# A change to a kernel

A Trainium2 kernel in raw Bass. Each change is traced through the code before it is run; then its result is given, and at the end why.

## The inputs

From the reference program:

~~~python
D_MODEL = 1024
BATCH = 1
SEQ = 256
DEPTH = 2
NORM_EPS = 1e-6
GLA_HEADS = 4
GLA_DV = D_MODEL // 8
GLA_DK = GLA_DV // 2
GLA_LOWRANK = 16
GLA_TAU = 16.0
GLA_CHUNK = 64
NSA_HEADS = 8
NSA_KV_GROUPS = 2
NSA_HEAD_DIM = D_MODEL // 16
CMP_BLOCK = 32
CMP_STRIDE = 16
CMP_HIDDEN = 4 * NSA_HEAD_DIM
SEL_BLOCK = 64
N_SELECT = 8
WINDOW = 512
Q_BLOCK = 128
D_INNER = 2 * D_MODEL
SSM_HEAD_DIM = 64
SSM_HEADS = D_INNER // SSM_HEAD_DIM
SSM_GROUPS = 4
SSM_STATE = 128
CONV_K = 4
SSM_CHUNK = 64
CONV_CH = D_INNER + 2 * SSM_GROUPS * SSM_STATE
FFN_DENSE = ((8 * D_MODEL // 3 + 127) // 128) * 128
N_EXPERTS = 8
TOP_K = 2
FFN_EXPERT = 7 * D_MODEL // 2
N_EVEN = (DEPTH + 1) // 2
N_ODD = DEPTH // 2
HYB_SPLITS = (GLA_HEADS * GLA_DK, GLA_HEADS * GLA_DK, GLA_HEADS * GLA_DV, GLA_LOWRANK, GLA_HEADS * GLA_DV,
              NSA_HEADS * NSA_HEAD_DIM, 6 * NSA_KV_GROUPS * NSA_HEAD_DIM, 3 * NSA_HEADS)
HYB_IN = sum(HYB_SPLITS)
SSM_SPLITS = (D_INNER, CONV_CH, SSM_HEADS)
def setup_inputs(seed=0):
    out = dict(first_inputs(seed))
    for name, value in second_inputs(seed + 1).items():
        if name != "x":
            out[name + "_2"] = value
    return out
def setup_inputs(seed=0):
    import zlib
    import numpy as np
    out = dict(_drawn_inputs(seed))
    spreads = {}
    factors = {'gla_gk_bias': 5.784,
     'gla_out_norm': 2.71,
     'nsa_cmp_pe': 5.432,
     'dense_mod_b': 3.024,
     'ssm_conv_b': 5.208,
     'ssm_d': 3.36,
     'moe_mod_b': 2.785,
     'norm1_g_2': 3.643,
     'ev_conv_b_2': 8.0,
     'ev_ln_g_2': 7.684,
     'ev_ln_b_2': 8.0,
     'ev_lq1_2': 6.696,
     'ev_lk1_2': 8.0,
     'ev_lq2_2': 8.0,
     'ev_lk2_2': 8.0,
     'ev_subln_g_2': 6.443,
     'od_hy_short_b_2': 8.0,
     'od_hy_b1_2': 8.0,
     'od_hy_freq1_2': 8.0,
     'od_hy_b2_2': 8.0,
     'od_hy_freq2_2': 8.0,
     'od_dn_alog_f_2': 8.0,
     'od_dn_dtb_f_2': 6.907,
     'od_dn_dtb_b_2': 3.666,
     'od_dn_norm_g_2': 8.0}
    for name, (base, spread) in spreads.items():
        noise = np.random.default_rng([zlib.crc32(name.encode()), seed]).standard_normal(out[name].shape)
        drawn = base * np.exp(spread * noise) if base else spread * noise
        out[name] = jnp.asarray(drawn.astype(out[name].dtype))
    for name, factor in factors.items():
        out[name] = (out[name] * factor).astype(out[name].dtype)
    return out
~~~

## The kernel

This version passes the check below. Parts that the changes do not touch are left out, as marked.

~~~python
from contextlib import ExitStack
import concourse.bass as bass
from concourse import mybir
import numpy as np
F32 = mybir.dt.float32
F32R = mybir.dt.float32r
U32 = mybir.dt.uint32
I32 = mybir.dt.int32
ALU = mybir.AluOpType
ACT = mybir.ActivationFunctionType
AX = mybir.AxisListType
MUL, ADD, SUB, MAX, MIN = ALU.mult, ALU.add, ALU.subtract, ALU.max, ALU.min
# ... lines 13 to 55 left out
        self.ap, self.name, self.before = ap, name, before
class Counts:
    def __init__(self, nc, ctx, banks):
        self.nc, self.ctx, self.banks = nc, ctx, banks
# ... lines 60 to 63 left out
        self.turn, self.kept, self.held_by = 0, {}, [None] * len(self.banks)
    def sem(self, name):
        if name not in self.sems:
            self.sems[name] = self.ctx.enter_context(self.nc.semaphore("s_" + name))
        return self.sems[name]
    def take(self, *name, keep=False):
# ... lines 70 to 73 left out
        b = Bank(self.banks[i], name, self.held_by[i])
        self.held_by[i] = name
        self.bank_of[name] = self.banks[i]
# ... lines 77 to 82 stand in the diff
        return self.bank_of[name]
class Signals:
    def __init__(self, g, counts, who):
# ... lines 86 to 91 left out
    def wait_ge(self, *name):
        if not self.c.counting:
            self._wait(*self.c.value[name])
        return self
    def wait_emptied(self, bank):
        if not self.c.counting and bank.before is not None:
            for one in self.c.emptied[bank.before]:
                self._wait(*one)
        return self
    def own(self):
        if self.mine is not None:
            self._wait(*self.mine)
        return self.g
# ... lines 105 to 124 left out
    def wait_marks(self, name, of="TVA"):
# ... lines 126 to 129 left out
    def barrier(self, name, of="TVA"):
        if self.c.counting:
            self.c.ends[name, self.who] = self.mine
        else:
            for e in of:
                if e != self.who and self.c.ends[name, e] is not None:
                    self._wait(*self.c.ends[name, e])
def bc(ap, shape):
    return ap.broadcast_to(list(shape))
class Memory:
    def __init__(self, nc, ctx, n, size=ARENA, parts=()):
# ... lines 141 to 152 left out
MODS = (("hyb_mod", 16, 1), ("hyb_gate", 8, 1), ("dense_mod", 24, 1), ("ssm_mod", 24, 1), ("moe_mod", 24, 1), ("ada0", 48, 2), ("ada1", 48, 2))
class Background:
    def __init__(self, step):
        self.left, self.step, self.j = list(MODS), step, 0
    def go(self, n=1):
# ... lines 158 to 165 left out
    def finish(self, name):
        while any(m[0] == name for m in self.left):
            self.go()
# ... lines 169 to 194 left out
def schedule():
    order = []
    def load(name, n=1):
# ... lines 198 to 201 left out
    bg = Background(step)
# ... lines 203 to 205 left out
        bg.go(2 if u in (6, 7) else 1)
# ... lines 207 to 276 left out
    def take(self, allowed, tag, key):
        place = min(allowed, key=lambda x: (self.key[x], x))
        before = self.holds.get(place)
        self.key[place], self.holds[place] = key, tag
        self.count[place] = self.count.get(place, 0) + 1
        return place, self.count[place], before
def program(nc, W, CS, SM, XIN, OUT):
    with ExitStack() as ctx:
        def sb(name, shape, dt=F32):
            return ctx.enter_context(nc.sbuf_tensor(name, shape, dt))
# ... lines 287 to 291 left out
        XT = sb("XT", [128, 8, 512])
        HT = sb("HT", [128, 8, 512])
        SC = sb("SC", [128, 24])
        C1 = sb("C1", [128, 8])
        RN = sb("RN", [128, 512])
        RT = sb("RT", [128, 40])
        macc = sb("macc", [128, 2, 2, 256])
        MN = {n: (sb("M_" + n, [128, nt, c]), sb("N_" + n, [128, 2, 8, c])) for n, nt, c in MODS}
        banks = [ctx.enter_context(nc.psum_tensor(f"ps{i}", [128, 512], F32)) for i in range(8)]
        counts = Counts(nc, ctx, banks)
        landed = [ctx.enter_context(nc.semaphore(f"s_landed{i}")) for i in range(RING + MORE)]
        landed2 = [ctx.enter_context(nc.semaphore(f"s_landed2_{i}")) for i in range(MORE)]
        s_in = {n: ctx.enter_context(nc.semaphore("s_in_" + n)) for n in ("c", "cst", "cst2", "sml", "x", "ctx")}
# ... lines 305 to 309 left out
        def slot(name, n):
            return index[name][n]
# ... lines 312 to 327 left out
        def wait_slot(s, i):
            place, n, _ = where[i]
            s.g.wait_ge(landed[place], 16 * n)
# ... lines 331 to 338 left out
        def sm(name, a=0, b=None, p=(0, 128)):
            o, k = so[name]
            return sml[p[0]:p[1], o + a:o + (k if b is None else b)]
# ... lines 342 to 344 left out
        ident, ones, eps, one = cs("ident"), cs("ones"), cs("eps"), cs("ones", 0, 1)
        def mm(g, out, pairs, first=True, final=True, loose=False):
# ... lines 347 to 353 left out
        def proj(g, i, c0, n, out, a, b):
            return mm(g, out, [(by8(i)[:, k, c0:c0 + n], HT[:, k, a:b]) for k in range(8)])
# ... lines 356 to 367 left out
        def halves(name):
# ... lines 369 to 373 left out
        def mod_pe(g, s):
            bank = {}
            def step(name, slots, j):
                M = MN[name][0]
# ... lines 378 to 397 left out
        def mod_dve(g, s):
            def step(name, slots, j):
                M, N = MN[name]
# ... lines 401 to 434 left out
        def sums_pe(g, s, x, tiles, wait):
# ... lines 436 to 442 left out
        def table_act(g, s):
            g.activation(RT[:, 0:1], eps, ACT.Sqrt).then_inc(*s.done("table"))
        def root_act(g, s, x, at, n, rows):
            s.wait_ge(x + ".sums")
            g.activation(RT[:, at:at + n], counts.bank(x + ".sums")[:, 0:n], ACT.Sqrt, bias=eps, scale=1.0 / rows).then_inc(
                *s.done(x + ".root", empties=(x + ".sums",)))
        def rstd_dve(g, s, x, at, n):
            s.wait_ge(x + ".root")
            g.reciprocal(RT[:, at:at + n], RT[:, at:at + n]).then_inc(*s.done(x + ".rstd"))
        def spread_pe(g, s, x, at, n):
# ... lines 453 to 460 left out
        def norm_pe(g, s, x, halves=(0,)):
# ... lines 462 to 469 left out
        def squares_act(g, s, x, ready=None, h=0):
            c = slice(h * 256, h * 256 + 256)
            for k in range(8):
                if ready is not None:
                    ready(h, k)
                g.activation(HT[:, k, c], XT[:, k, c], ACT.Square).then_inc(*s.done("norm.sq", x, h, k))
        def norm_root_act(g, s, x, h=0):
            c = slice(h * 256, h * 256 + 256)
            s.wait_ge("norm.sum", x, h)
            g.activation(RN[:, c], counts.bank("norm", x, h)[:, 0:256], ACT.Sqrt, bias=eps, scale=1.0 / 1024).then_inc(
                *s.done("norm.root", x, h, empties=("norm", x, h)))
        def norm_act(g, s, x, ready=None, halves=(0,)):
            for h in halves:
                squares_act(g, s, x, ready, h)
                norm_root_act(g, s, x, h)
        def shift_act(g, s, x, M, shift_at, hi=None, halves=(0,)):
            for h in halves:
                c = slice(h * 256, h * 256 + 256)
                for k in range(8):
                    s.wait_ge("norm.x", x, k, h)
                    g.activation((HT if hi is None else hi)[:, k, c], HT[:, k, c], ACT.Identity, bias=M[:, shift_at + k, h:h + 1]).then_inc(
                        *s.done("norm.h", x, k, h))
        def norm_dve(g, s, x, dst, weight, pair=None, M=None, shift_at=0, halves=(0,), between=None):
# ... lines 493 to 508 left out
        def mod_weight(name, i):
            return lambda k, h: MN[name][1][:, i, k, h:h + 1]
        def norm_done(s, x, halves=(0,)):
            for h in halves:
                s.wait_ge("norm.h", x, 7, h)
# ... lines 514 to 522 left out
        def down_begin(x):
            return [counts.take(x, m, keep=True) for m in range(4)]
        def down_slot(g, s, x, name, i, n, acc, rhs, ready, load=True, free=True):
# ... lines 526 to 540 left out
        def down_end(x):
            for m in range(4):
                counts.drop(x, m)
        def down_pe(g, s, x, name, n, rhs, ready, bg=None, load=True, free=True, later=None, steps=None):
# ... lines 545 to 550 left out
        def residual_dve(g, s, x, ready, M, gate_at, c=0):
# ... lines 552 to 644 left out
        hy.X = m_.get(1024, "p (j m c) -> p j m c", j=2, m=16)
# ... lines 646 to 650 left out
        hy.sc = [[m_.get(1024 * (q + 1), "p (h k) -> p h k", h=8) for _ in range(2)] for q in range(2)]
        hy.scc = [m_.get(128, "p (h k) -> p h k", h=8) for _ in range(2)]
        hy.PTc = [m_.get(128) for _ in range(2)]
        hy.mx = [m_.get(24, "p (b h) -> p b h", b=3) for _ in range(2)]
        hy.su = [m_.get(24, "p (b h) -> p b h", b=3) for _ in range(2)]
        hy.PT = [m_.get(2048, "p (h x q) -> p h x q", h=8, x=2)]
# ... lines 657 to 666 left out
        hy.sq = hy.AT.rearrange("p x h c -> p (x h c)")
# ... lines 668 to 676 left out
            def begin(u):
                i = slot("hyb_in", u)
                b = counts.take("hy.in", u)
                s.wait_emptied(b)
                wait_slot(s, i)
                return i, b
            def rows(u):
                i, b = begin(u)
                for h in range(2):
                    ins = proj(g, i, h * 128, 128, b.ap[:, h * 256:h * 256 + 256], 0, 256)
                ins.then_inc(*s.done("hy.in", u, frees=(i,)))
            def tokens(u):
                i, b = begin(u)
                for x in range(2):
                    ins = proj_tm(g, i, 0, 256, b.ap[:, x * 256:x * 256 + 256], x * 128)
                ins.then_inc(*s.done("hy.in", u, frees=(i,)))
# ... lines 693 to 879 left out
            def tokens(u):
                s.wait_ge("hy.in", u)
                c = (u - HY_V) * 256
                copy(hy.vtm[:, :, c:c + 256], pair2(counts.bank("hy.in", u)), "hy.pr", u, empties=("hy.in", u))
# ... lines 884 to 888 left out
            def exps(qt, br):
                s.wait_ge("hy.mx", qt, br)
                for h in range(8):
                    g.activation(hy.sc[qt][br][:, h, :], hy.sc[qt][br][:, h, :], ACT.Exp, bias=hy.mx[qt][:, br, h:h + 1],
                                 accum_out=hy.su[qt][:, br, h:h + 1]).then_inc(*s.done("hy.ex", qt, br, h))
            def gate(u):
                s.wait_ge("hy.in", u)
                n = u - HY_R
                g.activation(hy.rT[:, 2 * n:2 * n + 2, :], pair2(counts.bank("hy.in", u)), ACT.Silu).then_inc(
                    *s.done("hy.pr", u, empties=("hy.in", u)))
# ... lines 899 to 1222 left out
        ma.sq = m_.get(8 * 256, "p (k t) -> p k t", k=8)
# ... lines 1224 to 1413 left out
        def mamba_dve(g, s, bg):
# ... lines 1415 to 1454 left out
            def gated(q):
# ... lines 1456 to 1458 left out
                R = counts.bank("ma.wide", q)[:, 0:256]
# ... lines 1460 to 1589 left out
        def experts_pe(g, s, p):
            acc = {}
# ... lines 1592 to 1605 left out
            def up(b):
# ... lines 1607 to 1632 left out
            def down(n):
# ... lines 1634 to 1639 left out
                rows = [mo.hid[(3 * n + t) // 4 % 4][:, :, group((3 * n + t) % 4)] for t in range(3)]
# ... lines 1641 to 1676 left out
        def experts_act(g, s, p):
# ... lines 1678 to 1688 left out
            def up(b):
                s.wait_ge(p + ".up", b, 1)
                if b >= 2:
                    s.wait_ge(p + ".hu", b - 2)
                g.activation(mo.sg[b % 2], counts.bank(p + ".gu", b)[:, 0:256], ACT.Silu).then_inc(*s.done(p + ".sg", b))
# ... lines 1694 to 1711 left out
        def experts_dve(g, s, p, key):
# ... lines 1713 to 1719 left out
            def up(b):
                s.wait_ge(p + ".sg", b)
                if b >= 2:
                    s.wait_ge(p + ".turn", b - 2)
                g.tensor_tensor(mo.hu[b % 2], mo.sg[b % 2], counts.bank(p + ".gu", b)[:, 256:512], MUL).then_inc(*s.done(p + ".hu", b, empties=(p + ".gu", b)))
# ... lines 1725 to 1762 left out
        def again(g, s, body):
# ... lines 1764 to 1766 left out
            with g.If(v > 0):
                body("mp", mo.keys[1])
                body("mq", mo.keys[2])
                s.barrier("mp.end", "TVA")
            s.seen, s.mine = seen, mine
        def moe_pe(g, s, bg):
# ... lines 1773 to 1781 stand in the diff
            s.barrier("mo.end")
            again(g, s, lambda p, key: experts_act(g, s, p))
        def moe_dve(g, s, bg):
            route_dve(g, s, bg)
            experts_dve(g, s, "mo", mo.keys[0])
            s.barrier("mo.end")
# ... lines 1788 to 1802 left out
        ev = Stage()
        m_ = memory(5)
        ev.R = m_.get(512)
        ev.U = m_.get(4 * 2 * 286)
        ev.Uv = ev.U.rearrange("p (m s t) -> p m s t", m=4, s=2)
        ev.C = m_.get(2048, "p (m t) -> p m t", m=4)
        ev.qT = m_.get(2048, "p (m t) -> p m t", m=4)
        ev.kT = m_.get(2048, "p (m t) -> p m t", m=4)
        ev.vt = m_.get(2048, "p (x c) -> p x c", x=4)
        ev.oD = m_.get(2048, "p (m t) -> p m t", m=4)
        ev.sgm = [m_.get(512) for _ in range(2)]
        ev.lam = m_.get(8)
        ev.lw = m_.get(128)
        ev.sc = [[m_.get(512) for _ in range(2)] for _ in range(3)]
        ev.PT = [m_.get(512) for _ in range(2)]
        ev.mx = m_.get(32)
        ev.su = m_.get(32)
        ev.sq = ev.U[:, 0:2048]
        ev.of = ev.oD.rearrange("p m t -> p (m t)")
# ... lines 1822 to 1841 stand in the diff
                        b = counts.take("ev.v", n, x // 2)
                        s.wait_emptied(b)
# ... lines 1844 to 1973 stand in the diff
                    u = ev.Uv[:, m, :, j:j + 256]
                    if j == 0:
                        g.tensor_scalar(c2, u, sm("ev_conv_w", m, m + 1), sm("ev_conv_b", m, m + 1), MUL, ADD).then_inc(*s.done("ev.tap", m, 0))
                    else:
                        s.wait_ge("ev.tap", m, j - 1)
# ... lines 1979 to 2013 stand in the diff
                    for m in range(2):
                        s.wait_ge("ev.s_ps", t, m)
                        g.tensor_reduce(ev.mx[:, 2 * t + m:2 * t + m + 1], counts.bank("ev.s", t, m)[:, 0:n], AX.X, MAX, negate=True).then_inc(
                            *s.done("ev.mx", t, m))
                if t >= 1:
                    i = t - 1
                    n = 512 if ev.idx[i][0] < 2 else 256
                    c = 2 * i
                    s.wait_ge("ev.ex", i, 1)
                    g.reciprocal(ev.su[:, c:c + 2], ev.su[:, c:c + 2]).then_inc(*s.done("ev.cmb", i, 0))
                    s.own().tensor_tensor(ev.su[:, c + 1:c + 2], ev.su[:, c + 1:c + 2], lam[:, 3:4], MUL).then_inc(*s.done("ev.cmb", i, 1))
# ... lines 2025 to 2035 stand in the diff
        ml = [Stage(), Stage()]
        for q_ in range(2):
# ... lines 2038 to 2052 left out
        def mlp_pe(g, s, q, bg):
# ... lines 2054 to 2057 left out
            for c in range(T // 256):
                hs = [x[:, :, c * 256:c * 256 + 256] for x in mlp_pairs(q)]
                for r in range(17):
# ... lines 2061 to 2073 left out
                    if r == 1:
                        acc = [counts.take(f"{p}.down{c}", k, keep=True) for k in range(4)]
# ... lines 2076 to 2086 left out
        def mlp_act(g, s, q):
            m, p, T = ml[q], f"m{q}", 512 - 256 * q
            ready, before = mlp_before(q)
# ... lines 2090 to 2143 left out
        od.qT = m_.get(1024, "p (m t) -> p m t", m=4)
        kv_ = m_.get(4096)
        od.kv = kv_.rearrange("p (m s t) -> p m s t", m=8, s=2)
        od.kT = od.kv[:, 0:4, :, :].rearrange("p m s t -> p m (s t)")
# ... lines 2148 to 2177 left out
        od.X, od.XI, od.Aw, od.Cw = [[late_[:, i + 1024 * d:i + 1024 * d + 1024] for d in range(2)] for i in (0, 2048, 4096, 6144)]
        od.X, od.XI, od.A1 = [[compact(x) for x in y] for y in (od.X, od.XI, od.Aw)]
# ... lines 2180 to 2183 left out
        od.S = [[kv_[:, 1024 * d + 512 * i:1024 * d + 512 * i + 512].rearrange("p (h v) -> p h v", h=4) for i in range(2)] for d in range(2)]
# ... lines 2185 to 2187 left out
        od.of = od.Lf[0]
        od.osq = late_[:, 2048:3072]
# ... lines 2190 to 2214 left out
        def odd_pe(g, s, bg):
# ... lines 2216 to 2292 left out
            def tokens(o):
# ... lines 2294 to 2515 left out
            def tokens(o):
                for x in range(2):
                    s.wait_ge("od.utm_ps", o, x)
                    g.activation(od.utm[:, x, :], counts.bank("od.utm", o, x)[:, :], ACT.Copy).then_inc(*s.done("od.utm", o, x, empties=("od.utm", o, x)))
# ... lines 2520 to 2641 left out
        def odd_dve(g, s, bg):
            slots, _, _, _, _, decay = hyena_slots()
            def conv(name, m, dst, src, weight, bias, taps):
# ... lines 2645 to 2904 left out
        def sync(g, s):
# ... lines 2906 to 2914 left out
            s.barrier("end")
            g.dma_start(OUT.rearrange("(k p) t -> p k t", p=128), XT[:, :, 0:256]).then_inc(s_out, 16)
            g.wait_ge(s_out, 16)
        def tensor(g, s):
            bg = mod_pe(g, s)
            hybrid_pe(g, s, bg)
            dense_pe(g, s, bg)
# ... lines 2922 to 2927 stand in the diff
            odd_pe(g, s, bg)
            mlp_pe(g, s, 1, bg)
            norm_pe(g, s, "fin1")
            s.barrier("end")
        def vector(g, s):
            bg = mod_dve(g, s)
            hybrid_dve(g, s, bg)
            dense_dve(g, s, bg)
# ... lines 2936 to 2941 stand in the diff
            odd_dve(g, s, bg)
            mlp_dve(g, s, 1, bg)
            final_dve(g, s, "fin1", sm("final_g"))
            s.barrier("end")
        def scalar(g, s):
            g.dma_start(C1[:, :], SM[:, 0:8]).then_inc(s_in["c"], 16)
            g.dma_start(cst[:, 0:EARLY], CS[:, 0:EARLY]).then_inc(s_in["cst"], 16)
            g.dma_start(XT[:, :, 0:256], XIN[0].rearrange("(k p) t -> p k t", p=128)).then_inc(s_in["x"], 16)
            g.dma_start(sml[:, :], SM).then_inc(s_in["sml"], 16)
            g.dma_start(cst[:, EARLY:ncst], CS[:, EARLY:ncst]).then_inc(s_in["cst2"], 16)
            g.wait_ge(s_in["c"], 16)
            g.activation(SC[:, 0:8], C1[:, :], ACT.Silu).then_inc(*s.done("silu", "first"))
            g.wait_ge(s_in["cst"], 16)
            g.wait_ge(s_in["x"], 16)
            norm_act(g, s, "hy")
            g.wait_ge(s_in["sml"], 16)
            g.activation(SC[:, 8:24], sm("c2"), ACT.Silu).then_inc(*s.done("silu"))
            hybrid_act(g, s)
            dense_act(g, s)
# ... lines 2961 to 2967 stand in the diff
            mlp_act(g, s, 1)
            norm_act(g, s, "fin1", lambda h, k: s.wait_ge("res", "m1.down0", k))
            s.barrier("end")
# ... lines 2971 to 2975 left out
        counts.counting = False
# ... lines 2977 to 3060 left out
    I = np.concatenate([2 * np.cos(th), -2 * sn], 1) / 512
    I[:, 0] = 1.0 / 512
    I[:, 256] = alt / 512
    I = I.T
# ... lines 3065 to 3071 left out
def small(x):
# ... lines 3073 to 3075 left out
    def rows(a):
        a = np.asarray(a)
        z = np.zeros((128, a.shape[1]), f)
        z[:a.shape[0]] = a
        return z
    def wide(a):
# ... lines 3082 to 3113 left out
def weights(x):
    g = {k: np.asarray(v) for k, v in x.items()}
    def up(w, a=0, b=None):
        w = w[:, a:b]
        n = -(-w.shape[1] // 256) * 256
        if n != w.shape[1]:
            w = np.concatenate([w, np.zeros((w.shape[0], n - w.shape[1]), np.float32)], 1)
        return w.reshape(8, 128, n // 256, 256).transpose(2, 1, 0, 3).reshape(n // 256, 128, SLOT)
    def down(w):
        return w.reshape(-1, 2, 128, 1024).transpose(0, 2, 1, 3).reshape(-1, 128, SLOT)
# ... lines 3124 to 3131 left out
    F, X = 2816, 3584
    gu, ex = g["dense_w_gu"][0], g["moe_w_gu"][0]
    ab = ex.reshape(8, 2, 4, 128, 2, 14, 256).transpose(1, 0, 5, 3, 2, 4, 6).reshape(2, 112, 128, SLOT)
    return {
        "hyb_mod": up(g["hyb_mod_w"][0], 0, 2048), "hyb_gate": up(g["hyb_mod_w"][0], 2048), "dense_mod": up(g["dense_mod_w"][0]), "ssm_mod": up(g["ssm_mod_w"][0]),
        "moe_mod": up(g["moe_mod_w"][0]), "ada0": up(g["ada_w_2"][0]), "ada1": up(g["ada_w_2"][1]),
        "hyb_in": cat([up(low), up(w, 2064, 2320), up(qb), up(w, 2320, 2832), up(w, 256, 512), up(w, 0, 256), up(w, 512, 1024), up(w, 1040, 1552)]),
        "cmp_w1": cat([up(c[j, i * 1024:i * 1024 + 1024]) for j in range(2) for i in range(2)]),
        "hyb_out": down(g["hyb_w_out"][0]),
        "dense_g": up(gu, 0, F), "dense_u": up(gu, F), "dense_d": down(g["dense_w_down"][0]),
# ... lines 3142 to 3148 stand in the diff
    }
def kernel(**inputs):
    from concourse import bacc
# ... lines 3152 to 3170 left out
~~~

## The check

Each version is built for the chip and then run in the instruction-level simulator with its race detector on. The run must end, and the outputs must be finite and agree with the reference within bounds. A version can fail by a data race, a semaphore race, a deadlock, NaN or inf, wrong values, a read of memory that it has not written, or a refusal by the build. The simulator fills memory that was never written with NaN and refuses most reads of bytes that still belong to an earlier tile.

## Change 1, to the kernel above

~~~diff
--- before.py
+++ after.py
@@ -77,6 +77,8 @@
         if keep:
             self.kept[name] = i
         return b
+    def forget(self):
+        self.held_by = [h if i in self.kept.values() else None for i, h in enumerate(self.held_by)]
     def drop(self, *name):
         self.kept.pop(name)
     def bank(self, *name):
@@ -1773,9 +1775,9 @@
             route_pe(g, s, bg)
             experts_pe(g, s, "mo")
             s.barrier("mo.end")
-            counts.held_by[:] = [None] * 8
+            counts.forget()
             again(g, s, lambda p, key: experts_pe(g, s, p))
-            counts.held_by[:] = [None] * 8
+            counts.forget()
         def moe_act(g, s):
             route_act(g, s)
             experts_act(g, s, "mo")
@@ -1822,20 +1824,33 @@
         ev.idx = [(x, h) for x in range(4) for h in range(4)]
         def even_down(s, x):
             return counts.bank("ev.down", x)
+        EV_U, EV_G, EV_Q, EV_K, EV_V = (0, 2), (1, 3), (4, 5), (6, 7), (8, 9)
+        rope_order = [0, 4, 1, 5, 2, 6, 3, 7]
+        ev_steps = range(19)
+        def even_ctx_pe(g, s):
+            b = counts.take("norm", "even", 1)
+            s.wait_emptied(b)
+            for k in range(8):
+                s.wait_ge("ev.csq", k)
+                ins = mm(g, b.ap[:, 0:256], [(ones, HT[:, k, 256:512])], first=k == 0, final=k == 7)
+            ins.then_inc(*s.done("norm.sum", "even", 1))
+        def even_ctx_dve(g, s):
+            g.wait_ge(s_in["ctx"], 16)
+            for k in range(8):
+                g.tensor_tensor(HT[:, k, 256:512], XT[:, k, 256:512], XT[:, k, 256:512], MUL).then_inc(*s.done("ev.csq", k))
+            norm_dve(g, s, "even", HT, mod_weight("ada0", 0), halves=(1,))
         def even_pe(g, s, bg):
-            bg.finish("ada0")
-            norm_pe(g, s, "even", (1, 0))
-            norm_done(s, "even", (1, 0))
-            for n in range(8):
-                i = slot("ev_in", n)
-                wait_slot(s, i)
+            def rows(n, a, b_):
                 for h in range(2):
-                    b = counts.take("ev.in", n, h)
-                    s.wait_emptied(b)
-                    proj(g, i, h * 128, 128, b.ap[:, :], 0, 512).then_inc(*s.done("ev.in", n, h, frees=(i,) if h else ()))
-            for n in range(2):
-                bg.go()
-                i = slot("ev_in", 8 + n)
+                    ins = proj(g, slot("ev_in", n), h * 128, 128, counts.bank("ev.in", n, h)[:, a:b_], a, b_)
+                    if a == 0:
+                        ins.then_inc(*s.done("ev.in", n, h, frees=(slot("ev_in", n),) if h else ()))
+            def begin(n):
+                for h in range(2):
+                    s.wait_emptied(counts.take("ev.in", n, h))
+                wait_slot(s, slot("ev_in", n))
+            def tokens(n):
+                i = slot("ev_in", EV_V[n])
                 wait_slot(s, i)
                 for x in range(4):
                     if x % 2 == 0:
@@ -1844,130 +1859,184 @@
                     ins = proj_tm(g, i, 0, 256, b.ap[:, (x % 2) * 256:(x % 2) * 256 + 256], x * 128)
                     if x % 2:
                         ins.then_inc(*s.done("ev.v", n, x // 2, frees=(i,) if x == 3 else ()))
+            def scores(t):
+                x, h = ev.idx[t]
+                k0 = 0 if x < 2 else 256
+                s.wait_ge("ev.rope", 4 + h, 2)
+                for m in range(2):
+                    b = counts.take("ev.s", t, m)
+                    s.wait_emptied(b)
+                    q = slice(64 * m, 64 * m + 64)
+                    mm(g, b.ap[:, 0:512 - k0], [(ev.qT[q, h, x * 128:x * 128 + 128], ev.kT[q, h, k0:512])]).then_inc(*s.done("ev.s_ps", t, m))
+            def turned(i):
+                x, h = ev.idx[i]
+                b = counts.take("ev.pt", i)
+                s.wait_emptied(b).wait_ge("ev.p", i)
+                for k in range(4 if x < 2 else 2):
+                    ins = g.transpose(b.ap[:, k * 128:k * 128 + 128], ev.sc[i % 3][0][:, k * 128:k * 128 + 128], ident)
+                ins.then_inc(*s.done("ev.pt_ps", i))
+            def values(i):
+                x, h = ev.idx[i]
+                k0 = 0 if x < 2 else 2
+                if h == 0:
+                    held[0] = counts.take("ev.o", x, keep=True)
+                    s.wait_emptied(held[0])
+                s.wait_ge("ev.pt", i).wait_ge("ev.vt", 1, 1)
+                mm(g, held[0].ap[:, h * 128:h * 128 + 128], [(ev.vt[:, k0 + k, h * 128:h * 128 + 128], ev.PT[i % 2][:, k * 128:k * 128 + 128])
+                                                             for k in range(4 - k0)]).then_inc(*s.done("ev.o_ps", i))
+                if h == 3:
+                    counts.drop("ev.o", x)
+            def tiles_sums(p):
+                sums_pe(g, s, f"ev.rms{p}", [[(4 * x + h, ev.sq[:, (8 * p + 4 * x + h) * 128:(8 * p + 4 * x + h) * 128 + 128]) for h in range(4)] for x in range(2)],
+                        lambda x: s.wait_ge("ev.osq", 2 * p + x))
+            def out(c, i, ready):
+                down_slot(g, s, f"ev.down{c}", "ev_out", i, 4, acc[c], lambda k: (ev.C if k < 4 else ev.oD)[:, k % 4, c * 256:c * 256 + 256], ready,
+                          load=c == 0, free=c == 1)
+            held, acc = [None], {}
+            norm_done(s, "even", (1,))
+            for n in range(3):
+                begin(n)
+                rows(n, 256, 512)
+                if n == 0:
+                    norm_pe(g, s, "even")
+            norm_done(s, "even")
+            for n in range(3):
+                rows(n, 0, 256)
+            for n in range(3, 8):
+                begin(n)
+                rows(n, 0, 512)
+            bg.go()
+            tokens(0)
             s.wait_ge("ev.qk", 7)
-            for i in range(8):
+            for i in rope_order:
                 a = (ev.qT if i < 4 else ev.kT)[:, i % 4, 0:256]
                 b = counts.take("ev.rope", i)
                 s.wait_emptied(b)
                 mm(g, b.ap[:, 0:256], [(cs("perm"), a)]).then_inc(*s.done("ev.rope_ps", i))
-            b = counts.take("ev.mean")
-            s.wait_emptied(b).wait_ge("ev.tap", 3, 30)
-            mm(g, b.ap[:, :], [(ones, ev.C[:, m, :]) for m in range(4)]).then_inc(*s.done("ev.mean_ps"))
-            b = counts.take("ev.var")
-            s.wait_emptied(b).wait_ge("ev.sq")
-            mm(g, b.ap[:, :], [(ones, ev.sq[:, m * 512:m * 512 + 512]) for m in range(4)]).then_inc(*s.done("ev.var_ps"))
-            s.barrier("ev.conv")
-            for t in range(18):
+            bg.go()
+            tokens(1)
+            for t in ev_steps:
                 if t < 16:
-                    x, h = ev.idx[t]
-                    k0 = 0 if x < 2 else 256
-                    for m in range(2):
-                        b = counts.take("ev.s", t, m)
-                        s.wait_emptied(b)
-                        q = slice(64 * m, 64 * m + 64)
-                        mm(g, b.ap[:, 0:512 - k0], [(ev.qT[q, h, x * 128:x * 128 + 128], ev.kT[q, h, k0:512])]).then_inc(*s.done("ev.s_ps", t, m))
-                if t >= 2:
-                    i = t - 2
-                    x, h = ev.idx[i]
-                    k0 = 0 if x < 2 else 2
-                    b = counts.take("ev.pt", i)
-                    s.wait_emptied(b).wait_ge("ev.p", i)
-                    for k in range(4 - k0):
-                        ins = g.transpose(b.ap[:, k * 128:k * 128 + 128], ev.sc[i % 3][0][:, k * 128:k * 128 + 128], ident)
-                    ins.then_inc(*s.done("ev.pt_ps", i))
-                    if h == 0:
-                        o = counts.take("ev.o", x, keep=True)
-                        s.wait_emptied(o)
-                    s.wait_ge("ev.pt", i)
-                    mm(g, o.ap[:, h * 128:h * 128 + 128], [(ev.vt[:, k0 + k, h * 128:h * 128 + 128], ev.PT[i % 2][:, k * 128:k * 128 + 128])
-                                                          for k in range(4 - k0)]).then_inc(*s.done("ev.o_ps", i))
-                    if h == 3:
-                        counts.drop("ev.o", x)
-            sums_pe(g, s, "ev.rms", [[(t, ev.sq[:, t * 128:t * 128 + 128]) for t in range(16)]], lambda k: s.wait_ge("ev.osq"))
-            spread_pe(g, s, "ev.rms", 9, 16)
-            for c in range(2):
-                down_pe(g, s, f"ev.down{c}", "ev_out", 4, lambda k: (ev.C if k < 4 else ev.oD)[:, k % 4, c * 256:c * 256 + 256], [("ev.og", 3)],
-                        load=c == 0, free=c == 1)
+                    scores(t)
+                if 2 <= t < 18:
+                    turned(t - 2)
+                if 3 <= t < 19:
+                    values(t - 3)
+                if t == 1:
+                    b = counts.take("ev.mean")
+                    s.wait_emptied(b).wait_ge("ev.tap", 3, 30)
+                    mm(g, b.ap[:, :], [(ones, ev.C[:, m, :]) for m in range(4)]).then_inc(*s.done("ev.mean_ps"))
+                if t == 4:
+                    b = counts.take("ev.var")
+                    s.wait_emptied(b).wait_ge("ev.sq")
+                    mm(g, b.ap[:, :], [(ones, ev.sq[:, m * 512:m * 512 + 512]) for m in range(4)]).then_inc(*s.done("ev.var_ps"))
+            tiles_sums(0)
+            acc[0] = down_begin("ev.down0")
+            out(0, 0, [("ev.C", 1)])
+            tiles_sums(1)
+            out(0, 1, [("ev.C", 3)])
+            spread_pe(g, s, "ev.rms0", 9, 8)
+            out(0, 2, [("ev.og", 1)])
+            spread_pe(g, s, "ev.rms1", 17, 8)
+            out(0, 3, [])
+            down_end("ev.down0")
+            acc[1] = down_begin("ev.down1")
+            for i in range(4):
+                out(1, i, [("ev.og", 3)] if i == 2 else [])
+            down_end("ev.down1")
             s.mark("ev.end")
         def even_act(g, s):
-            g.wait_ge(s_in["ctx"], 16)
-            norm_act(g, s, "even", lambda h, k: None if h else s.wait_ge("norm.x", "fin0", k, 0), (1, 0))
-            shift_act(g, s, "even", MN["ada0"][0], 0, halves=(1, 0))
+            def gate(p):
+                for h in range(2):
+                    s.wait_ge("ev.in", EV_G[p], h)
+                    if p:
+                        s.wait_ge("ev.glu", h)
+                    g.activation(ev.sgm[h].rearrange("p (s t) -> p s t", s=2), counts.bank("ev.in", EV_G[p], h)[:, :].rearrange("p (s t) -> p s t", s=2),
+                                 ACT.Sigmoid).then_inc(*s.done("ev.gate", 2 * p + h, empties=("ev.in", EV_G[p], h)))
+            def exps(t):
+                x, h = ev.idx[t]
+                n = 512 if x < 2 else 256
+                if t >= 3:
+                    s.wait_ge("ev.pt_ps", t - 3)
+                for m in range(2):
+                    s.wait_ge("ev.mx", t, m)
+                    g.activation(ev.sc[t % 3][m][:, 0:n], counts.bank("ev.s", t, m)[:, 0:n], ACT.Exp, bias=ev.mx[:, 2 * t + m:2 * t + m + 1],
+                                 accum_out=ev.su[:, 2 * t + m:2 * t + m + 1]).then_inc(*s.done("ev.ex", t, m, empties=("ev.s", t, m)))
+            def turned(i):
+                n = 512 if ev.idx[i][0] < 2 else 256
+                s.wait_ge("ev.pt_ps", i)
+                if i >= 2:
+                    s.wait_ge("ev.o_ps", i - 2)
+                g.activation(ev.PT[i % 2][:, 0:n], counts.bank("ev.pt", i)[:, 0:n], ACT.Copy).then_inc(*s.done("ev.pt", i, empties=("ev.pt", i)))
+            def values(x):
+                s.wait_ge("ev.o_ps", 4 * x + 3)
+                g.activation(ev.oD[:, :, x * 128:x * 128 + 128], counts.bank("ev.o", x)[:, :].rearrange("p (h q) -> p h q", h=4),
+                             ACT.Copy).then_inc(*s.done("ev.oD", x))
+                s.wait_ge("ev.var_ps")
+                g.activation(ev.sq[:, x * 512:x * 512 + 512].rearrange("p (h q) -> p h q", h=4), counts.bank("ev.o", x)[:, :].rearrange("p (h q) -> p h q", h=4),
+                             ACT.Square).then_inc(*s.done("ev.osq", x, empties=("ev.o", x)))
+            def smooth(m):
+                s.wait_ge("ev.ln")
+                g.activation(ev.C[:, m, :], ev.C[:, m, :], ACT.Silu, bias=sm("ln_b", m, m + 1), scale=sm("ln_g", m, m + 1)).then_inc(*s.done("ev.C", m))
+            shift_act(g, s, "even", MN["ada0"][0], 0, halves=(1,))
+            norm_act(g, s, "even", lambda h, k: s.wait_ge("norm.x", "fin0", k, 0))
+            shift_act(g, s, "even", MN["ada0"][0], 0)
             s.wait_ge("ev.pad", 1)
+            for p in range(2):
+                for h in range(2):
+                    m = 2 * p + h
+                    s.wait_ge("ev.in", EV_U[p], h)
+                    g.activation(ev.Uv[:, m, :, 15:271], counts.bank("ev.in", EV_U[p], h)[:, :].rearrange("p (s t) -> p s t", s=2), ACT.Copy).then_inc(
+                        *s.done("ev.u", m, empties=("ev.in", EV_U[p], h)))
+                gate(p)
             for n in range(4):
                 for h in range(2):
-                    m = 2 * (n % 2) + h
-                    ps = counts.bank("ev.in", n, h)[:, :].rearrange("p (s t) -> p s t", s=2)
-                    s.wait_ge("ev.in", n, h)
-                    if n < 2:
-                        g.activation(ev.Uv[:, m, :, 15:271], ps, ACT.Copy).then_inc(*s.done("ev.u", m, empties=("ev.in", n, h)))
-                    else:
-                        if n == 3:
-                            s.wait_ge("ev.glu", h)
-                        g.activation(ev.sgm[h].rearrange("p (s t) -> p s t", s=2), ps, ACT.Sigmoid).then_inc(
-                            *s.done("ev.gate", m, empties=("ev.in", n, h)))
-            for n in range(4):
-                for h in range(2):
-                    s.wait_ge("ev.in", 4 + n, h)
-                    g.activation((ev.qT if n < 2 else ev.kT)[:, 2 * (n % 2) + h, :], counts.bank("ev.in", 4 + n, h)[:, :], ACT.Copy,
-                                 scale=0.125 if n < 2 else 1.0).then_inc(*s.done("ev.qk", 2 * n + h, empties=("ev.in", 4 + n, h)))
+                    i = EV_Q[0] + n
+                    s.wait_ge("ev.in", i, h)
+                    g.activation((ev.qT if n < 2 else ev.kT)[:, 2 * (n % 2) + h, :], counts.bank("ev.in", i, h)[:, :], ACT.Copy,
+                                 scale=0.125 if n < 2 else 1.0).then_inc(*s.done("ev.qk", 2 * n + h, empties=("ev.in", i, h)))
+            s.wait_ge("ev.lam0")
+            g.activation(ev.lam[:, 0:2], ev.lam[:, 0:2], ACT.Exp).then_inc(*s.done("ev.lam1"))
             for n in range(2):
                 for x in range(2):
                     s.wait_ge("ev.v", n, x)
                     g.activation(ev.vt[:, 2 * x:2 * x + 2, n * 256:n * 256 + 256], counts.bank("ev.v", n, x)[:, :].rearrange("p (x c) -> p x c", x=2),
                                  ACT.Copy).then_inc(*s.done("ev.vt", n, x, empties=("ev.v", n, x)))
-            s.wait_ge("ev.lam0")
-            g.activation(ev.lam[:, 0:2], ev.lam[:, 0:2], ACT.Exp).then_inc(*s.done("ev.lam1"))
-            table_act(g, s)
-            s.wait_ge("ev.cent")
-            g.activation(ev.sq, ev.C.rearrange("p m t -> p (m t)"), ACT.Square).then_inc(*s.done("ev.sq"))
-            s.wait_ge("ev.var_ps")
-            for i in range(2):
-                c = slice(i * 256, i * 256 + 256)
-                g.activation(RN[:, c], counts.bank("ev.var")[:, c], ACT.Sqrt, bias=eps, scale=1.0 / 512).then_inc(
-                    *s.done("ev.root", i, empties=("ev.var",) if i else None))
-            s.wait_ge("ev.ln")
-            for m in range(4):
-                g.activation(ev.C[:, m, :], ev.C[:, m, :], ACT.Silu, bias=sm("ln_b", m, m + 1), scale=sm("ln_g", m, m + 1)).then_inc(*s.done("ev.C", m))
-            s.barrier("ev.conv")
-            for t in range(18):
+            for t in ev_steps:
                 if t < 16:
-                    x, h = ev.idx[t]
-                    n = 512 if x < 2 else 256
-                    if t >= 3:
-                        s.wait_ge("ev.pt_ps", t - 3)
-                    for m in range(2):
-                        s.wait_ge("ev.mx", t, m)
-                        g.activation(ev.sc[t % 3][m][:, 0:n], counts.bank("ev.s", t, m)[:, 0:n], ACT.Exp, bias=ev.mx[:, 2 * t + m:2 * t + m + 1],
-                                     accum_out=ev.su[:, 2 * t + m:2 * t + m + 1]).then_inc(*s.done("ev.ex", t, m, empties=("ev.s", t, m)))
-                if t >= 2:
-                    i = t - 2
-                    x, h = ev.idx[i]
-                    n = 512 if x < 2 else 256
-                    s.wait_ge("ev.pt_ps", i)
-                    if i >= 2:
-                        s.wait_ge("ev.o_ps", i - 2)
-                    g.activation(ev.PT[i % 2][:, 0:n], counts.bank("ev.pt", i)[:, 0:n], ACT.Copy).then_inc(*s.done("ev.pt", i, empties=("ev.pt", i)))
-                    if h == 3:
-                        s.wait_ge("ev.o_ps", i)
-                        g.activation(ev.oD[:, :, x * 128:x * 128 + 128], counts.bank("ev.o", x)[:, :].rearrange("p (h q) -> p h q", h=4),
-                                     ACT.Copy).then_inc(*s.done("ev.oD", x, empties=("ev.o", x)))
-            table_act(g, s)
-            s.own().activation(ev.sq, ev.of, ACT.Square).then_inc(*s.done("ev.osq"))
-            root_act(g, s, "ev.rms", 9, 16, 128)
+                    exps(t)
+                if 2 <= t < 18:
+                    turned(t - 2)
+                if t >= 6 and t % 4 == 2:
+                    values((t - 6) // 4)
+                if t == 2:
+                    s.wait_ge("ev.cent")
+                    g.activation(ev.sq, ev.C.rearrange("p m t -> p (m t)"), ACT.Square).then_inc(*s.done("ev.sq"))
+                if t == 5:
+                    s.wait_ge("ev.var_ps")
+                    for i in range(2):
+                        c = slice(i * 256, i * 256 + 256)
+                        g.activation(RN[:, c], counts.bank("ev.var")[:, c], ACT.Sqrt, bias=eps, scale=1.0 / 512).then_inc(
+                            *s.done("ev.root", i, empties=("ev.var",) if i else None))
+                if t in (16, 17):
+                    for m in (2 * (t - 16), 2 * (t - 16) + 1):
+                        smooth(m)
+            for p in range(2):
+                root_act(g, s, f"ev.rms{p}", 9 + 8 * p, 8, 128)
             s.mark("ev.end")
         def even_dve(g, s, bg):
-            bg.finish("ada0")
-            g.wait_ge(s_in["ctx"], 16)
-            norm_dve(g, s, "even", HT, mod_weight("ada0", 0), halves=(1, 0))
+            norm_dve(g, s, "even", HT, mod_weight("ada0", 0))
             g.memset(ev.Uv[:, :, :, 0:15].rearrange("p m s t -> p (m s) t"), 0.0).then_inc(*s.done("ev.pad", 0))
             g.memset(ev.Uv[:, :, :, 271:286].rearrange("p m s t -> p (m s) t"), 0.0).then_inc(*s.done("ev.pad", 1))
-            for m in range(4):
+            l4 = sm("lqk").rearrange("p (a b d) -> p a b d", a=2, b=2)
+            lwv, lam = ev.lw.rearrange("p (a d) -> p a d", a=2), ev.lam
+            g.tensor_tensor(lwv, l4[:, :, 0, :], l4[:, :, 1, :], MUL).then_inc(*s.done("ev.lw"))
+            s.own().tensor_reduce(lam[:, 0:2], lwv, AX.X, ADD).then_inc(*s.done("ev.lam0"))
+            taps = [(j, m) for p in (0, 2) for j in range(31) for m in (p, p + 1)]
+            def glu(m):
                 s.wait_ge("ev.gate", m)
                 u = ev.Uv[:, m, :, 15:271]
                 g.tensor_tensor(u, u, ev.sgm[m % 2].rearrange("p (s t) -> p s t", s=2), MUL).then_inc(*s.done("ev.glu", m))
-            s.own()
-            taps = [(j, m) for p in (0, 2) for j in range(31) for m in (p, p + 1)]
             def convolve(n):
                 for j, m in taps[0:2 * n]:
                     c2 = ev.C[:, m, :].rearrange("p (s t) -> p s t", s=2)
@@ -1979,35 +2048,25 @@
                         g.scalar_tensor_tensor(out=c2, in0=u, scalar=sm("ev_conv_w", 4 * j + m, 4 * j + m + 1), in1=c2, op0=MUL, op1=ADD).then_inc(
                             *s.done("ev.tap", m, j))
                 del taps[0:2 * n]
-            convolve(40)
+            for p in range(2):
+                glu(2 * p)
+                glu(2 * p + 1)
+                s.own()
+                convolve(24 if p else 31)
             for n in range(2):
                 bg.go()
-                convolve(6)
-            convolve(62)
-            for i in range(8):
+                convolve(4 if n == 0 else 3)
+            for i in rope_order:
                 a = (ev.qT if i < 4 else ev.kT)[:, i % 4, 0:256]
                 sw = ev.sgm[i % 2][:, 0:256]
                 s.wait_ge("ev.rope_ps", i)
                 s.own().tensor_tensor(sw, counts.bank("ev.rope", i)[:, 0:256], cs("sin"), MUL).then_inc(*s.done("ev.rope", i, 0, empties=("ev.rope", i)))
                 s.own().tensor_tensor(a, a, cs("cos"), MUL).then_inc(*s.done("ev.rope", i, 1))
                 s.own().tensor_tensor(a, a, sw, ADD).then_inc(*s.done("ev.rope", i, 2))
-            l4 = sm("lqk").rearrange("p (a b d) -> p a b d", a=2, b=2)
-            lwv, lam = ev.lw.rearrange("p (a d) -> p a d", a=2), ev.lam
-            g.tensor_tensor(lwv, l4[:, :, 0, :], l4[:, :, 1, :], MUL).then_inc(*s.done("ev.lw"))
-            s.own().tensor_reduce(lam[:, 0:2], lwv, AX.X, ADD).then_inc(*s.done("ev.lam0"))
             s.wait_ge("ev.lam1")
             g.tensor_tensor(lam[:, 2:3], lam[:, 1:2], lam[:, 0:1], SUB).then_inc(*s.done("ev.lam", 0))
             s.own().tensor_scalar(lam[:, 3:4], lam[:, 2:3], -0.2, None, ADD).then_inc(*s.done("ev.lam", 1))
             s.own().tensor_scalar(lam[:, 4:5], sm("subln"), 0.8, None, MUL).then_inc(*s.done("ev.lam", 2))
-            s.wait_ge("ev.mean_ps")
-            g.tensor_scalar(ev.R, counts.bank("ev.mean")[:, :], 1.0 / 512, None, MUL).then_inc(*s.done("ev.mean", empties=("ev.mean",)))
-            s.own().tensor_tensor(ev.C, ev.C, bc(ev.R.unsqueeze(1), (128, 4, 512)), SUB).then_inc(*s.done("ev.cent"))
-            for i in range(2):
-                c = slice(i * 256, i * 256 + 256)
-                s.wait_ge("ev.root", i)
-                g.reciprocal(RN[:, c], RN[:, c]).then_inc(*s.done("ev.rstd", i))
-            s.own().tensor_tensor(ev.C, ev.C, bc(RN[:, :].unsqueeze(1), (128, 4, 512)), MUL).then_inc(*s.done("ev.ln"))
-            s.barrier("ev.conv")
             for t in range(17):
                 if t < 16:
                     n = 512 if ev.idx[t][0] < 2 else 256
@@ -2025,11 +2084,26 @@
                     s.own().tensor_scalar(ev.sc[i % 3][0][:, 0:n], ev.sc[i % 3][0][:, 0:n], ev.su[:, c:c + 1], None, MUL).then_inc(*s.done("ev.cmb", i, 2))
                     s.own().scalar_tensor_tensor(out=ev.sc[i % 3][0][:, 0:n], in0=ev.sc[i % 3][1][:, 0:n], scalar=ev.su[:, c + 1:c + 2],
                                                  in1=ev.sc[i % 3][0][:, 0:n], op0=MUL, op1=ADD).then_inc(*s.done("ev.p", i))
-            rstd_dve(g, s, "ev.rms", 9, 16)
-            for m in range(4):
-                s.wait_ge("ev.rms.wide", m)
-                g.scalar_tensor_tensor(out=ev.oD[:, m, :], in0=ev.oD[:, m, :], scalar=lam[:, 4:5], in1=counts.bank("ev.rms.wide", m)[:, :], op0=MUL,
-                                       op1=MUL).then_inc(*s.done("ev.og", m, empties=("ev.rms.wide", m)))
+                if t == 2:
+                    s.wait_ge("ev.mean_ps")
+                    g.tensor_scalar(ev.R, counts.bank("ev.mean")[:, :], 1.0 / 512, None, MUL).then_inc(*s.done("ev.mean", empties=("ev.mean",)))
+                    s.own().tensor_tensor(ev.C, ev.C, bc(ev.R.unsqueeze(1), (128, 4, 512)), SUB).then_inc(*s.done("ev.cent"))
+                if t in (7, 8):
+                    c = slice((t - 7) * 256, (t - 7) * 256 + 256)
+                    s.wait_ge("ev.root", t - 7)
+                    g.reciprocal(RN[:, c], RN[:, c]).then_inc(*s.done("ev.rstd", t - 7))
+                if t in (9, 10):
+                    m = slice(2 * (t - 9), 2 * (t - 9) + 2)
+                    s.wait_ge("ev.rstd", 1)
+                    g.tensor_tensor(ev.C[:, m, :], ev.C[:, m, :], bc(RN[:, :].unsqueeze(1), (128, 2, 512)), MUL).then_inc(
+                        *(s.done("ev.ln") if t == 10 else s.done("ev.ln0")))
+            for x in range(4):
+                if x % 2 == 0:
+                    rstd_dve(g, s, f"ev.rms{x // 2}", 9 + 4 * x, 8)
+                s.wait_ge(f"ev.rms{x // 2}.wide", x % 2).wait_ge("ev.osq", x)
+                o = ev.oD[:, :, x * 128:x * 128 + 128]
+                g.scalar_tensor_tensor(out=o, in0=o, scalar=lam[:, 4:5], in1=counts.bank(f"ev.rms{x // 2}.wide", x % 2)[:, :].rearrange(
+                    "p (h q) -> p h q", h=4), op0=MUL, op1=MUL).then_inc(*s.done("ev.og", x, empties=(f"ev.rms{x // 2}.wide", x % 2)))
             for c in range(2):
                 residual_dve(g, s, f"ev.down{c}", ("down", f"ev.down{c}", 3), MN["ada0"][0], 16, c)
             s.mark("ev.end")
@@ -2922,6 +2996,7 @@
             mamba_pe(g, s, bg)
             moe_pe(g, s, bg)
             s.barrier("fin0")
+            even_ctx_pe(g, s)
             norm_pe(g, s, "fin0")
             even_pe(g, s, bg)
             mlp_pe(g, s, 0, bg)
@@ -2936,6 +3011,7 @@
             mamba_dve(g, s, bg)
             moe_dve(g, s, bg)
             s.barrier("fin0")
+            even_ctx_dve(g, s)
             final_dve(g, s, "fin0", sm("final_norm"))
             even_dve(g, s, bg)
             mlp_dve(g, s, 0, bg)
@@ -2961,7 +3037,9 @@
             mamba_act(g, s)
             moe_act(g, s)
             s.barrier("fin0")
-            norm_act(g, s, "fin0")
+            squares_act(g, s, "fin0")
+            norm_root_act(g, s, "even", 1)
+            norm_root_act(g, s, "fin0")
             even_act(g, s)
             mlp_act(g, s, 0)
             odd_act(g, s)
@@ -3142,7 +3220,7 @@
         "ssm_in": cat([up(si, 5120), up(si, 4096, 5120), up(si, 2048, 4096), up(si, 0, 2048)]), "ssm_out": down(g["ssm_w_out"][0]),
         "moe_a": ab[0], "moe_b": ab[1],
         "moe_d": down(g["moe_w_down"][0].reshape(-1, 1024)),
-        "ev_in": up(g["ev_w_in_2"][0]), "ev_out": down(g["ev_w_out_2"][0]),
+        "ev_in": up(g["ev_w_in_2"][0])[[0, 2, 1, 3, 4, 5, 6, 7, 8, 9]], "ev_out": down(g["ev_w_out_2"][0]),
         "m0_1": up(g["mlp_w1_2"][0]), "m0_2": down(g["mlp_w2_2"][0]),
         "od_in": cat([up(od, 2048, 2560), up(od, 1536, 2048), up(od, 0, 1536), up(od, 2560, 3584), up(od, 3584)]), "w3": w3, "dft": dft()[::-1], "od_out": down(g["od_w_out_2"][0]),
         "m1_1": up(g["mlp_w1_2"][1]), "m1_2": down(g["mlp_w2_2"][1]),
~~~

### Trace

1. Hunks in order.
- `Counts.forget` clears `held_by` except for kept banks; both resets in `moe_pe` now call it.
- `even_pe` is rewritten. Columns 256:512 of `ev_in` slots 0-2 come first and rope order changes. A second `bg.go()` now follows the ropes. Mean and var move into the attention loop, the RMS is split in two, and `out` calls `down_slot` directly. `bg.finish("ada0")` and the `ev.conv` barrier go.
- `even_act` interleaves u and gate, and moves the square, root and Silu into loop steps 2, 5, 16 and 17.
- `even_dve`: lambda products move earlier, taps are regrouped, and layer norm runs at t=2, 7-10.
- `tensor`/`vector`/`scalar` call the new context-half norm after `fin0`.
- `ev_in` is permuted on the host.

2. Permutation: `[0, 2, 1, 3, ...]` puts u0, gate0, u1, gate1 in slots 0-3. `EV_U=(0, 2)` and `EV_G=(1, 3)` agree, and q, k, v stay at 4-9. The slots are still first waited in order 0 to 9, with `bg.go` before 8 and before 9. The `schedule` lines for `ev_in` are left out; the diff does not alter them.

3. Context norm. DVE waits `s_in["ctx"]`, writes eight squares into `HT[:, k, 256:512]` and increments `ev.csq`. PE waits each and signals `norm.sum even 1`. Act does the fin0 squares, then `norm_root_act(even, 1)`, then the fin0 root. PE issues in the same order: `even_ctx_pe`, `norm_pe fin0`. DVE runs `norm_dve` on half 1, then `final_dve`. No cycle. Could DVE overwrite the squares before PE has read them? Its writes follow `norm.root`, which follows `norm.sum`; closed. Act no longer waits for ctx, but its half-1 reads are of HT after `norm.x`, so nothing is lost.

4. Is `RN[:, 0:256]` overwritten while `final_dve` reads it? Act squares for `even` half 0 wait `norm.x fin0 k` for all eight k before the root; closed. The same waits protect HT 0:256, because `norm.x fin0` follows the PE sum.

5. The ada0 weights are read without `bg.finish`. If work had remained there, both engines would now put it off to a later `bg.go`, past that read. How much `go` consumes earlier is in left-out lines; nothing printed shows a remainder.

6. Split projection banks. Suppose one bank is kept by a mod, leaving 7. Takes: even1, fin0, in0a, in0b, even0, in1a, in1b, in2a (even1's bank), in2b (fin0's bank). Both reused banks are emptied by Act roots. `in3a` takes in0a's bank only after `rows(0, 0, 256)`, so no half-filled bank is reassigned. The second group's `first_mm` clears bits but not data, per the Trainium skill's PSUM page, so columns 256:512 survive. `ev.in` is incremented on the later half, and matmuls complete in program order, so Act sees both halves.

7. Gate and taps. `gate(1)` waits `ev.glu h`; DVE does glu 0 and 1 before `convolve(31)`, so there is no cycle. Taps: 31+24+4+3 = 62 pairs, all 124 entries. `s.own()` stands between glu and tap 0 and also covers the pads. sgm is reused by rope after `rope_ps`, which follows `ev.qk 7` and so follows both gates.

8. Rope against background. PE: go, tokens(0), 8 ropes, go, tokens(1). DVE: go, go, ropes. Can a rope bank stall PE before the second go while DVE waits in it? With 8 free banks no rope reuses a rope bank; with 7 the last rope needs rope 0 emptied by DVE. That blocks only if DVE's second step waits for PE's matching step. The mod lines are left out. `bank = {}` outside `step`, and `forget` sparing kept banks, point to one bank per mod held over all its steps. The mod remaining here can run on through `mlp_pe` and `odd_pe`, which also take `bg`, so a wait only at a mod's end would not fall here. This stays a risk rather than a finding.

9. Attention loop, first trips. t=0: s0. t=1: s1, mean after `ev.tap 3 30`. t=2: s2, then `turned(0)` waits p0, made by DVE at t=1. DVE at t=2 makes p1, then waits `mean_ps`, issued by PE at t=1. Act at t=2 does exps 2 and turned(0), then waits `ev.cent`, which needs only that DVE work. PE at t=4 waits `ev.sq`. With 7 banks, pt0 takes s0a, o0 takes mean's bank, var takes s3a and pt4 takes var's; each was emptied at an earlier step of Act or DVE (var's at Act t=5). Closed.

10. Middle trips: Act values(0) at t=6 waits `o_ps 3`, which PE issues at t=6, and `var_ps`, so writing `ev.sq` cannot hit the variance reads. values(4) takes a bank at t=7 after the drop, ordered by `empties`. RN is rooted at Act t=5, reciprocated at DVE t=7 and 8, and multiplied at 9 and 10 after `rstd 1`. The write of C there follows Act's square through `var_ps` and root. Act's Silu at 16 and 17 waits `ev.ln`, the later half.

11. Without the conv barrier: scores wait `ev.rope 4+h, 2`. Order 0, 4, 1, 5 puts q of head h first, so it is covered. Values wait `ev.vt 1 1`. `sc` slot reuse waits `pt_ps t-3`, which follows `ev.p`. `PT` reuse waits `o_ps i-2`. lam is written on DVE before the loop, and `s.own()` precedes its first use.

12. Last trips: Act t=18 does values(3) after `o_ps 15`, PE's last. The RMS tile offset `(8p+4x+h)*128` equals Act's `x*512 + h*128`. RT columns 9-16 and 17-24 lie within 40. `wide` x now holds heads by tokens, matching `oD[:, :, x*128:...]` viewed as `(h q)`. DVE finishes og 0 and 1, then rstd for p=1, which spread 1 needs; PE's `out(0, 2)` waits og 1 only.

13. `out` readiness: slot 0 uses C 0-1, slot 1 C 2-3, slot 2 oD columns 0:256, which need og 0 and 1; all named in order. Column 1 waits og 3 at slot 2. Whether `down_slot` waits `ready` on every i is left out. With four down banks and one mod bank kept, three remain: rms1.sums, rms0.wide 0 and 1, then reuse after the Act root and og 0. No stall. down1 reuses banks through the residual of down0, which needs only og 3 and down0.

14. `forget` compares indices `i` with `kept.values()`, which stores `i`. Rebinding `held_by` is harmless, as `take` reads the attribute. It preserves the mod's before-name, which is safer than clearing it.

15. No printed line shows a fault. The riskiest new access is the in-loop overwrite of `ev.sq` by attention squares, closed by `s.wait_ge("ev.var_ps")`. The remaining risk is a hang over the ropes' banks and the second `bg.go`, resting on unseen lines. A pass is forecast.

Verdict before the run: it passes the check (chance of passing: 76 in 100).

### Result

The version passed the check. It also gave the right result on a Trainium2 chip.

## Why change 1 passed

A near version failed with a data race:

~~~text
PsumBankConflict: PSUM bank conflict (core 0): DVE READ(ps0) and the earlier PE WRITE(ps0) both use PSUM bank 0, partitions 0-31, and nothing orders them: the earlier instruction is PE instruction #11007 and engine DVE is only synchronized with PE instructions through #10995.
Prior Instruction I-24586 :  PE Matmult out=[dt.float32@ps0_set:[[512, 128], [1, 256]]] in=[dt.float32r@FR6_2_set+1792:[[4096, 128], [1, 256]], dt.float32r@FR6_1_set+4864:[[6144, 128], [1, 128]]] start_tensor_calc=False stop_tensor_calc=False tile_size=(128, 128) tile_position=(0, 0) 
[cut]
~~~

From that version to this one:

~~~diff
--- before.py
+++ after.py
@@ -78,4 +78,6 @@
             self.kept[name] = i
         return b
+    def forget(self):
+        self.held_by = [h if i in self.kept.values() else None for i, h in enumerate(self.held_by)]
     def drop(self, *name):
         self.kept.pop(name)
@@ -1774,7 +1776,7 @@
             experts_pe(g, s, "mo")
             s.barrier("mo.end")
-            counts.held_by[:] = [None] * 8
+            counts.forget()
             again(g, s, lambda p, key: experts_pe(g, s, p))
-            counts.held_by[:] = [None] * 8
+            counts.forget()
         def moe_act(g, s):
             route_act(g, s)
~~~

The place most open to breakage is a PSUM bank kept across the two resets in `moe_pe`. `take` records `Bank(self.banks[i], name, self.held_by[i])`, and `wait_emptied` waits only if `bank.before is not None`. The rule from the code: a bank whose `held_by` entry was cleared is handed on with no wait for its last reader. `forget` clears only banks that are not in `self.kept`; a kept one keeps its owner's name, so the first take after its `drop` still waits.

The near version differs only there: `counts.held_by[:] = [None] * 8` wiped kept entries too. Its message fits: PE #11007 wrote 256 columns of `ps0` before a DVE read of that bank, with DVE synchronized only through #10995. The message names neither owner.

The kernel before the change had the same resets and passed. The lines that set its bank rotation are left out, so what protected it cannot be read off. The Trainium skill's PSUM page says two engines on one bank and quadrant at once raise an error; no chip run of the near version is shown, while this version was right on one.

The trace in hindsight. The forecast was right. The deciding matter is step 14, which says `forget` "preserves the mod's before-name, which is safer than clearing it" but does not follow a cleared name through `wait_emptied` to a missing wait; step 15 ranked the overwrite of `ev.sq` as riskiest instead. Recounted against the code: 62 tap pairs are 124 entries, Act's values(3) falls at t=18, and RT columns end at 24 of 40. Step 5 rested on the left-out schedule, step 8 guessed how long a modulation bank is held, and step 13 left open whether `down_slot` waits each time. The pass settles that none of these broke the simulated run.

To carry over. When a reset clears per-bank owner records that later waits depend on, check whether any bank is still kept across it; after a barrier the banks not kept may lose their record, a kept one only if something else orders its next writer after its last reader.
